# A change to a kernel

A Trainium2 kernel in raw Bass. Each change is traced through the code before it is run; then its result is given, and at the end why.

## The inputs

From the reference program:

~~~python
D_MODEL = 2048
BATCH = 1
SEQ = 1024
DEPTH = 1
CHUNK = 64
N_MEM = 256
EPS = 1e-6
ROPE_THETA = 10000.0
A_HEADS = 16
A_KV_HEADS = 2
A_GROUP = A_HEADS // A_KV_HEADS
A_HEAD_DIM = 64
A_WINDOW = 128
A_WIN_CHUNKS = A_WINDOW // CHUNK
A_WIDTH = A_HEADS * A_HEAD_DIM
B_HEADS = 4
B_NOPE = 128
B_ROPE = 64
B_V = 128
B_Q_RANK = 512
B_KV_RANK = 256
B_WIDTH = B_HEADS * B_V
Q_BLOCK = 128
M_HEADS = 4
M_HEAD_DIM = 128
M_WIDTH = M_HEADS * M_HEAD_DIM
MIX_WIDTH = A_WIDTH + B_WIDTH + M_WIDTH
IN_SPLITS = (A_WIDTH, A_KV_HEADS * A_HEAD_DIM, A_KV_HEADS * A_HEAD_DIM, A_WIDTH,
             B_Q_RANK, B_KV_RANK, B_ROPE, B_WIDTH,
             M_WIDTH, M_WIDTH)
IN_WIDTH = sum(IN_SPLITS)
kernel_name = 'hybrid_swa_mla_memxattn_gated_layer'
_drawn_inputs = setup_inputs
def setup_inputs(seed: int = 0) -> dict:
    key = jax.random.key(seed)
    ks = jax.random.split(key, 24)
    def nrm(k, shape, scale):
        return jax.random.normal(k, shape, dtype=jnp.float32) * scale
    def gain(k, shape):
        return 1.0 + 0.02 * jax.random.normal(k, shape, dtype=jnp.float32)
    x = nrm(ks[0], (BATCH, SEQ, D_MODEL), 1.0)
    mem = nrm(ks[1], (BATCH, N_MEM, D_MODEL), 1.0)
    offset = jax.random.randint(ks[2], (BATCH, 1), 0, 16, dtype=jnp.int32) * CHUNK
    positions = (offset + jnp.arange(SEQ, dtype=jnp.int32)[None, :]).astype(jnp.int32)
    return {
        'x': x,
        'mem': mem,
        'positions': positions,
        'g_in': gain(ks[3], (DEPTH, D_MODEL)),
        'w_in': nrm(ks[4], (DEPTH, D_MODEL, IN_WIDTH), D_MODEL ** -0.5),
        'a_g_q': gain(ks[5], (DEPTH, A_HEAD_DIM)),
        'a_g_k': gain(ks[6], (DEPTH, A_HEAD_DIM)),
        'a_sinks': nrm(ks[7], (DEPTH, A_HEADS), 0.5),
        'b_g_cq': gain(ks[8], (DEPTH, B_Q_RANK)),
        'b_w_q_up': nrm(ks[9], (DEPTH, B_Q_RANK, B_HEADS * (B_NOPE + B_ROPE)), B_Q_RANK ** -0.5),
        'b_g_ckv': gain(ks[10], (DEPTH, B_KV_RANK)),
        'b_w_kv_up': nrm(ks[11], (DEPTH, B_KV_RANK, B_HEADS * (B_NOPE + B_V)), B_KV_RANK ** -0.5),
        'b_g_q_nope': gain(ks[12], (DEPTH, B_NOPE)),
        'b_g_q_rope': gain(ks[13], (DEPTH, B_ROPE)),
        'b_g_k_nope': gain(ks[14], (DEPTH, B_NOPE)),
        'b_g_k_rope': gain(ks[15], (DEPTH, B_ROPE)),
        'm_g_mem': gain(ks[16], (DEPTH, D_MODEL)),
        'm_w_kv': nrm(ks[17], (DEPTH, D_MODEL, 2 * M_WIDTH), D_MODEL ** -0.5),
        'm_g_q': gain(ks[18], (DEPTH, M_HEAD_DIM)),
        'm_g_k': gain(ks[19], (DEPTH, M_HEAD_DIM)),
        'w_o': nrm(ks[20], (DEPTH, MIX_WIDTH, D_MODEL), MIX_WIDTH ** -0.5),
    }
def setup_inputs(seed=0):
    import zlib
    import numpy as np
    out = dict(_drawn_inputs(seed))
    spreads = {}
    factors = {'g_in': 8.0,
     'a_g_q': 8.0,
     'a_g_k': 8.0,
     'a_sinks': 8.0,
     'b_g_cq': 8.0,
     'b_g_ckv': 8.0,
     'b_g_q_nope': 8.0,
     'b_g_q_rope': 8.0,
     'b_g_k_nope': 8.0,
     'b_g_k_rope': 8.0,
     'm_g_mem': 8.0,
     'm_g_q': 8.0,
     'm_g_k': 8.0}
    for name, (base, spread) in spreads.items():
        noise = np.random.default_rng([zlib.crc32(name.encode()), seed]).standard_normal(out[name].shape)
        drawn = base * np.exp(spread * noise) if base else spread * noise
        out[name] = __import__('jax').numpy.asarray(drawn.astype(out[name].dtype))
    for name, factor in factors.items():
        out[name] = (out[name] * factor).astype(out[name].dtype)
    return out
~~~

## The kernel

This version passes the check below. Parts that the changes do not touch are left out, as marked.

~~~python
from contextlib import ExitStack
import concourse.bass as bass
import numpy as np
from concourse import mybir
F32 = mybir.dt.float32
F32R = mybir.dt.float32r
I32 = mybir.dt.int32
# ... lines 8 to 13 stand in the diff
KT = D // P
TT = SEQ // P
HALF = 512
NMEM = 256
CHUNK = 64
NCHUNK = SEQ // CHUNK
AH, AKV, AD = 16, 2, 64
AJ = AH // AKV
BH, BN, BR, BV = 4, 128, 64, 128
BQR, BKVR = 512, 256
MH, MD = 4, 128
EPS = 1e-6
SCALE_A = AD ** -0.5
SCALE_B = (BN + BR) ** -0.5
SCALE_M = MD ** -0.5
BIG = 3.0e38
TWO_PI = 2 * float(np.pi)
# ... lines 31 to 44 left out
SPLIT = 2
def wait(e, sem, value):
    if isinstance(value, int) and value <= 0:
        return
    e.wait_ge(sem, value)
class Steps:
    def __init__(self, engine, sem):
        self.engine, self.sem, self.n = engine, sem, 0
    def did(self, ins):
        ins.then_inc(self.sem, 1)
        self.n = self.n + 1
    def settle(self):
        self.engine.wait_ge(self.sem, self.n)
def pipelined(engine, n, body, steps=(), tail=2):
    before = [s.n for s in steps]
# ... lines 60 to 71 left out
def layer(nc, io):
    with ExitStack() as ctx:
        def sem(name):
            return ctx.enter_context(nc.semaphore(name))
        top = [(nc.sbuf_base + 31) // 32 * 32]
# ... lines 77 to 81 left out
        def at(name, shape, dt, offset):
            return nc.alloc_sbuf_tensor_at(name, shape, dt, offset=offset)
        R0, R1 = region(KT * SEQ * 4), region(KT * SEQ * 4)
        WRAW = region(RAW * 4096)
        WHI, WLO = region(SPLIT * 4096), region(SPLIT * 4096)
# ... lines 87 to 99 left out
        h_lo = at("h_lo", [P, KT, SEQ], F32R, R1)
        x_raw = at("x_raw", [P, KT, SEQ], F32, R1)
        m_hi = at("m_hi", [P, KT, NMEM], F32R, R0)
        m_lo = at("m_lo", [P, KT, NMEM], F32R, R1)
        mem_raw = at("mem_raw", [P, KT, NMEM], F32, R1)
        m_sq = at("m_sq", [P, KT, NMEM], F32, R0 + 16384)
        m_sums = at("m_sums", [P, NMEM], F32, R1 + 20480)
        m_parts = at("m_parts", [P, 4, NMEM], F32, R1 + 16384)
        kr_a = at("kr_a", [BR, SEQ], F32, R0 + 33792)
        kr_b = at("kr_b", [P, TT, 1, BR], F32, R0 + 37888)
        kr_c = at("kr_c", [P, TT, BR], F32, R0 + 39936)
        kr_d = at("kr_d", [P, TT, 2, BR], F32, R0 + 41984)
        kr_t = at("kr_t", [P, TT, 1, 32], F32, R0 + 46080)
        mixed = at("mixed", [P, KT, SEQ], F32, R1)
        w_raw = at("w_raw", [P, RAW, 1024], F32, WRAW)
        w_hi = at("w_hi", [P, SPLIT, 1024], F32R, WHI)
        w_lo = at("w_lo", [P, SPLIT, 1024], F32R, WLO)
        S = at("S", [P, 8, HALF], F32, RS)
        T = at("T", [P, 8, HALF], F32, RT)
# ... lines 119 to 126 stand in the diff
        tab_at = top[0]
        tab = small("tab", [P, 4, TT, 32])
        sumsq = at("sumsq", [P, SEQ], F32, RS)
        sum_row = at("sum_row", [P, SEQ], F32, RS + 4096)
        rs_row_at = top[0]
        rs_row = small("rs_row", [P, SEQ])
        rs_col = small("rs_col", [P, TT])
        ms_col = small("ms_col", [P, 2])
# ... lines 135 to 146 stand in the diff
        mhalf = small("mhalf", [P, 1])
        kmT = at("kmT", [P, MH, NMEM], F32, rs_row_at)
        vM = at("vM", [P, 2, MH * MD], F32, tab_at)
        ss = small("ss", [P, 64])
        rr = small("rr", [P, 64])
        st = small("st", [P, 2, 5, 8])
# ... lines 153 to 160 left out
        ukv_raw = at("ukv_raw", [P, 2, 1024], F32, ukv_raw_at)
        u_in = at("u_in", [P, 2, 768], F32, R1 + 57344)
        put = inside(R1, 16384)
# ... lines 164 to 169 stand in the diff
        a_kn = at("a_kn", [P, TT, P], F32, WHI)
        a_p = at("a_p", [P, 2, 8, P], F32, WHI)
        a_q_at = at("a_q_at", [CHUNK, 2, 4096], F32, RS)
        a_q = a_q_at[:, :, 0:AJ * P]
        a_qT = at("a_qT", [P, 2, AJ, CHUNK], F32, WRAW + 8192)
        a_pT = at("a_pT", [P, 2, 2 * HALF], F32, RS + 8192)
        a_v = small("a_v", [P, 2, P])
        nothing = small("nothing", [P, 1])
        b_p = at("b_p", [P, 2, SEQ], F32, WRAW)
        b_pT = at("b_pT", [P, 2, SEQ], F32, RT + 8192)
        c_km = at("c_km", [P, 2, HALF], F32, WHI + 4096)
        c_q = at("c_q", [P, 2, MH * MD], F32, RS)
        c_qT = at("c_qT", [P, 2, MH, P], F32, RS + 4096)
        c_pT = at("c_pT", [P, 2, 2 * HALF], F32, RS + 8192)
        c_p = at("c_p", [P, 2, MH, NMEM], F32, RT)
        ps = ctx.enter_context(nc.psum_tensor("ps", [P, 8, HALF], F32))
        def scratch(name, shape):
            return nc.dram_tensor(name, shape, F32, kind="Internal").ap()
        kv_s = scratch("kv_s", [SEQ, HALF])
# ... lines 189 to 213 left out
        kr_raw, kr_back, kr_nat, kr_sq, kr_norm, kr_turned, kr_kept = (
            sem("kr_raw"), sem("kr_back"), sem("kr_nat"), sem("kr_sq"), sem("kr_norm"), sem("kr_turned"), sem("kr_kept"))
        uq_loaded, ukv_loaded, up_hi, up_lo = sem("uq_loaded"), sem("ukv_loaded"), sem("up_hi"), sem("up_lo")
        u_loaded = [sem(f"u_loaded{i}") for i in range(2)]
        u_turned, u_chi, u_clo, u_up_q, u_up, u_sq = (
            sem("u_turned"), sem("u_chi"), sem("u_clo"), sem("u_up_q"), sem("u_up"), sem("u_sq"))
        u_q_out, u_kv_out = sem("u_q_out"), sem("u_kv_out")
        u_ms, u_rr, u_done, u_qn, u_kn, u_qr = (
            sem("u_ms"), sem("u_rr"), sem("u_done"), sem("u_qn"), sem("u_kn"), sem("u_qr"))
        u_qn_kept, u_kn_kept, u_qr_kept = sem("u_qn_kept"), sem("u_kn_kept"), sem("u_qr_kept")
        class Attention:
            def __init__(self, b):
                self.q_loaded = [sem(f"{b}_q_loaded{i}") for i in range(2)]
                self.gates_loaded = sem(f"{b}_gates_loaded")
                self.turned, self.qT = sem(f"{b}_turned"), sem(f"{b}_qT")
                self.scored, self.max, self.exp = sem(f"{b}_scored"), sem(f"{b}_max"), sem(f"{b}_exp")
                self.p, self.p_turned, self.pT = sem(f"{b}_p"), sem(f"{b}_p_turned"), sem(f"{b}_pT")
# ... lines 231 to 237 stand in the diff
        N_CONSTS = 4
        block = ctx.enter_context(nc.Block())
        NTOK = G_MEM0
        POST_MEM = NTOK
        NPOST = NTOK + 2
        ROOTS = {G_KV: 24, G_CQ: 8, G_AQ0: 64, G_AQ1: 64, G_MQ: 32}
        OUT_GROUPS = D // HALF
# ... lines 245 to 250 stand in the diff
                if not first:
                    sp.wait_ge(hi_ready, n - (RAW - 1))
                    sp.wait_ge(lo_ready, n - (RAW - 1))
                sp.dma_start(w_raw[:, slot, :], io["w"][n]).then_inc(w_loaded[slot], 16)
            def load_x(k2):
                sp.dma_start(x_raw[:, 2 * k2:2 * k2 + 2, :],
                             io["xT"][2 * k2:2 * k2 + 2].rearrange("k p s -> p k s")).then_inc(x_loaded[k2], 16)
            load_w(0, 0, first=True)
            for k in range(2):
                sp.dma_start(x_raw[:, k, :], io["xT"][k]).then_inc(x0_loaded[k], 16)
# ... lines 261 to 266 left out
            with sp.Fori(1, mid // RAW) as i:
# ... lines 268 to 273 left out
            sp.wait_ge(w_used, CH_KR + 1)
            for t in range(TT):
                if t >= 2:
                    sp.wait_ge(u_turned, t - 1)
                sp.dma_start(u_in[:, t % 2, 0:BQR], cq_s[t * P:(t + 1) * P, :]).then_inc(u_loaded[t % 2], 16)
                sp.dma_start(u_in[:, t % 2, BQR:], kv_s[t * P:(t + 1) * P, 256:]).then_inc(u_loaded[t % 2], 16)
            sp.wait_ge(w_used, CH_OUT)
            sp.wait_ge(t_stored, 16 * NPOST)
            sp.dma_start(a_kn[:], kv_s[:, 0:P].rearrange("(t p) n -> p t n", p=P)).then_inc(kn_loaded, 16)
            sp.dma_start(c_km[:], km_s.rearrange("(t p) n -> p t n", p=P)).then_inc(km_loaded, 16)
            aq = aq_s.rearrange("s a n -> s (a n)")
            def load_q(c, par):
                wait(sp, A.turned, c - 1)
                sp.dma_start(a_q[:, par, :], aq[bass.ds(c * CHUNK, CHUNK), :]).then_inc(A.q_loaded[par], 16)
            def load_v(c, par):
                wait(sp, A.pv, c - 1)
                row = max(c - 1, 0) if isinstance(c, int) else c - 1
                sp.dma_start(a_v[:, par, :], kv_s[bass.ds(row * CHUNK, P), P:2 * P]).then_inc(a_v_loaded[par], 16)
            def load_a(i):
                for par in range(2):
                    c = i * 2 + par
                    load_v(c, par)
                    if below(c + 4, NCHUNK):
                        load_q(c + 4, par)
            load_q(0, 0)
            load_q(1, 1)
            sp.wait_ge(u_done, TT)
            sp.dma_start(vM[:], vm_s.rearrange("(t p) n -> p t n", p=P)).then_inc(vm_loaded, 16)
            load_q(2, 0)
            load_q(3, 1)
            pipelined(sp, NCHUNK // 2, load_a)
            def load_mq(t, par):
                wait(sp, M.turned, t - 1)
                sp.dma_start(c_q[:, par, :], mq_s[bass.ds(t * P, P), :]).then_inc(M.q_loaded[par], 16)
            sp.wait_ge(A.turned, NCHUNK)
            for t in range(6):
                load_mq(t, t % 2)
            sp.wait_ge(B.p_turned, len(BSTEPS))
# ... lines 312 to 325 left out
        def _(pool):
            steps = Steps(pool, pool_sem)
# ... lines 328 to 333 left out
            pool.dma_start(row_gains[:], io["rows"].to_broadcast([P, row_gains.shape[-1]])).then_inc(consts_loaded, 16)
# ... lines 335 to 339 left out
            def rms_col(wave, sums, width, col):
# ... lines 341 to 343 left out
                pool.dma_start(row_s[wave:wave + 1, 0:width], row[0:1, :]).then_inc(row_stored, 16)
# ... lines 345 to 350 left out
                g.tensor_tensor(col[:], col[:], mhalf[:].to_broadcast([P, width // P]), ALU.pow).then_inc(col_ready, 1)
# ... lines 352 to 363 left out
            pool.dma_start(rs_row[:], row_s[2:3, :].to_broadcast([P, SEQ])).then_inc(rs_row_loaded, 16)
            rows = lambda a: a.rearrange("(t p) n -> p t n", p=P)
# ... lines 366 to 395 left out
            for m in range(2):
                pool.wait_ge(t_ready, POST_MEM + m + 1)
                pool.dma_start(rows(km_s if m == 0 else vm_s), T[:, 0:2, :]).then_inc(t_stored, 16)
            for t in range(TT):
                pool.wait_ge(u_ms, t + 1)
                g.tensor_tensor(rr[:, 0:12], ss[:, 0:12], mhalf[:].to_broadcast([P, 12]), ALU.pow).then_inc(u_rr, 1)
            pool.wait_ge(u_up, TT)
            pool.wait_ge(u_done, TT)
            for i in range(NCHUNK // 2):
                wait(pool, A.gates_loaded, 16 * i)
                wait(pool, A.gated, 2 * i - 4)
# ... lines 407 to 409 left out
            for h in range(BH):
                wait(pool, B.gates_loaded, 16 * h)
                pool.wait_ge(A.gated, NCHUNK - 2 * (BH - h))
                pool.dma_start(mixed[:, AJ + h, :], gate_s[AJ + h]).then_inc(B.gates_loaded, 16)
            for i in range(TT // 2):
                wait(pool, M.gates_loaded, 16 * i)
                pool.wait_ge(B.gated, TT * (i + 1) - 1)
# ... lines 417 to 422 left out
            for og in range(OUT_GROUPS + 2):
                if og >= 2:
                    buf = (S, T)[og % 2]
                    parts = 1 if og - 2 < OUT_GROUPS - 1 else 4
                    for part in range(parts):
                        a, b = TT * part // parts, TT * (part + 1) // parts
                        pool.wait_ge(acc_free, TT * (NTOK + og - 2) + b)
                        pool.dma_start(yr[:, a:b, (og - 2) * HALF:(og - 1) * HALF], buf[:, a:b, :]).then_inc(out_stored, 16)
                if og < OUT_GROUPS:
# ... lines 432 to 434 left out
                    pool.dma_start(buf[:], xr[:, :, og * HALF:(og + 1) * HALF]).then_inc(res_loaded[og % 2], 16)
# ... lines 436 to 441 left out
        def _(act):
            a = nc.scalar
            act.dma_start(cols[:], io["cols"]).then_inc(g_loaded, 16)
            def high(n):
                act.wait_ge(w_loaded[n % RAW], 16 * (n // RAW + 1))
                wait(act, w_used, n - SPLIT + 1)
                a.activation(w_hi[:, n % SPLIT, :], w_raw[:, n % RAW, :], ACT.Copy).then_inc(hi_ready, 1)
# ... lines 449 to 453 left out
            for c in range(CPG):
                high(c)
                for k in X_TILES[c]:
                    act.wait_ge(x_loaded[k // 2] if k >= 2 else x0_loaded[k], 16)
                    a.activation(h_hi[:, k, :], x_raw[:, k, :], ACT.Copy, scale=g_x[:, k:k + 1]).then_inc(h_hi_ready, 1)
# ... lines 459 to 462 left out
            def evacuate(group):
                if group == 0:
                    act.wait_ge(col_ready, 1)
                wait(act, t_ready, group)
                for t in range(TT):
# ... lines 468 to 471 left out
                    a.activation(S[:, t, :], ps[:, t, :], ACT.Copy, scale=rs_col[:, t:t + 1]).then_inc(acc_free, 1)
# ... lines 473 to 503 left out
            a.activation(kr_a[:], ps[0:BR, 0:2, :].rearrange("p a n -> p (a n)"), ACT.Copy).then_inc(kr_raw, 1)
# ... lines 505 to 509 left out
            def up_in(t):
                act.wait_ge(u_turned, t + 1)
                wait(act, u_up, t - 1)
                a.activation(c_hi[:, t % 2].rearrange("p k s -> p (k s)"),
                             ps[:, 0:2, :].rearrange("p a n -> p (a n)")[:, 0:768], ACT.Copy).then_inc(u_chi, 1)
# ... lines 515 to 517 left out
            for m in range(2):
# ... lines 519 to 521 left out
                for t in range(2):
                    act.wait_ge(mem_done, m + 1) if t == 0 else act.wait_ge(w_used, CH_MEM + CPG * (m + 1))
                    a.activation(S[:, t, :], ps[:, MEM_BANKS[m][t], :], ACT.Copy, scale=ms_col[:, t:t + 1]
                                 ).then_inc(mem_free, 1)
                if m == 0:
                    act.wait_ge(mem_free, 2)
                    act.wait_ge(t_stored, 16 * NTOK)
                    a.activation(T[:, 0:2, :], S[:, 0:2, :], ACT.Square).then_inc(t_square, 1)
# ... lines 530 to 539 stand in the diff
                    act.wait_ge(ukv_loaded, 32)
                    a.activation(ukv_hi[:], ukv_raw[:], ACT.Copy).then_inc(up_hi, 1)
                    high(n + 7)
                    up_in(0)
            def up_out(t):
# ... lines 545 to 548 left out
                wait(act, u_done, t - 1)
                a.activation(u_out[:, t % 2, 0:768], ps[:, 2:4, :].rearrange("p a n -> p (a n)")[:, 256:1024], ACT.Copy
                             ).then_inc(u_q_out, 1)
                act.wait_ge(u_up, t + 1)
                a.activation(u_out[:, t % 2, 768:1280], ps[:, 4, :], ACT.Copy).then_inc(u_kv_out, 1)
                a.activation(vB[:, t, :], ps[:, 5, :], ACT.Copy).then_inc(u_kv_out, 1)
            def up_square(t):
                wait(act, u_kn, t - 1)
                act.wait_ge(u_q_out, t + 1)
                act.wait_ge(u_kv_out, 2 * (t + 1))
# ... lines 559 to 567 stand in the diff
            def keys_kept():
                act.wait_ge(kn_turned, 1)
                a.activation(a_kT[:], ps[:, 0:2, :].rearrange("p a n -> p (a n)"), ACT.Copy).then_inc(kn_kept, 1)
            def memory_keys_kept():
                act.wait_ge(km_turned, 1)
                a.activation(kmT[:].rearrange("p h s -> p (h s)"), ps[:, 0:2, :].rearrange("p a n -> p (a n)"), ACT.Copy
                             ).then_inc(km_kept, 1)
            banks = lambda a, b: ps[:, a:b, :].rearrange("p a n -> p (a n)")
            def turn_q(at_, c, par):
                act.wait_ge(at_.turned, c + 1)
                wait(act, at_.scored, c - 1)
                qT = a_qT if at_ is A else c_qT
                a.activation(qT[:, par].rearrange("p j s -> p (j s)"), ps[:, 0, :], ACT.Copy).then_inc(at_.qT, 1)
            def exponents(at_, c, par):
                act.wait_ge(at_.max, c + 1)
                wait(act, at_.p_turned, c - 1)
                if at_ is A:
                    a.activation(st[:, par, 4, :], st[:, par, 4, :], ACT.Exp, scale=SCALE_A)
                    for e in range(8):
                        ins = a.activation(a_p[:, par, e, :], ps[:, 2 + 2 * par + e // 4, e % 4 * P:(e % 4 + 1) * P],
# ... lines 588 to 595 stand in the diff
                        ins = a.activation(c_p[:, par, h, :],
                                           ps[:, 2 + 2 * par + h // 2, h % 2 * NMEM:(h % 2 + 1) * NMEM], ACT.Exp,
                                           bias=st[:, par, 1, h:h + 1], scale=SCALE_M, accum_out=st[:, par, 2, h:h + 1])
                ins.then_inc(at_.exp, 1)
            def keep_pT(at_, c, par):
                act.wait_ge(at_.p_turned, c + 1)
                wait(act, at_.pv, c - 1)
                pT = {A: a_pT, B: b_pT, M: c_pT}[at_]
                width = (BSTEPS[c][1] + 1) * P if at_ is B else 2 * HALF
                a.activation(pT[:, par, 0:width], banks(6, 8)[:, 0:width], ACT.Copy).then_inc(at_.pT, 1)
# ... lines 606 to 650 left out
            def high_mixed(k):
                if k == AJ + BH:
                    act.wait_ge(M.gated, TT)
                a.activation(h_hi[:, k, :], mixed[:, k, :], ACT.Copy).then_inc(h_hi_ready, 1)
# ... lines 655 to 668 left out
        def _(dve):
            v = nc.vector
            steps = Steps(dve, dve_sem)
            def do(ins):
                steps.did(ins)
                steps.settle()
            def low(n):
                dve.wait_ge(hi_ready, n + 1)
                wait(dve, w_used, n - SPLIT + 1)
                v.tensor_tensor(w_lo[:, n % SPLIT, :], w_raw[:, n % RAW, :], w_hi[:, n % SPLIT, :].bitcast(F32),
                                ALU.subtract).then_inc(lo_ready, 1)
            dve.wait_ge(g_loaded, 16)
            do(v.memset(sumsq[:], 0.0))
            for c in range(CPG):
                low(c)
                for k in X_TILES[c]:
# ... lines 685 to 690 left out
                    wait(dve, sq_used, k)
                    v.tensor_tensor(sumsq[:], sumsq[:], sq, ALU.add).then_inc(sq_used, 1)
# ... lines 693 to 715 left out
            def rotary(src, dst, n, k, tmp):
                x1, x2 = src[:, :, :, 0:32], src[:, :, :, 32:64]
                d1, d2 = dst[:, :, :, 0:32], dst[:, :, :, 32:64]
# ... lines 719 to 748 left out
            def post(group):
                out = []
                if group == G_KV:
# ... lines 752 to 763 left out
                    out.append(lambda: (dve.wait_ge(trig_ready, 2), tables(g_ak)))
# ... lines 765 to 771 left out
                elif group in (G_AQ0, G_AQ1):
# ... lines 773 to 784 left out
                    d1, d2 = heads(T[:])[:, :, :, 0:32], heads(T[:])[:, :, :, 32:64]
# ... lines 786 to 793 left out
                elif group in (G_CQ, G_MQ):
                    n, width, gain = (TT, BQR, g_cq) if group == G_CQ else (4 * TT, MD, g_mq)
# ... lines 796 to 855 left out
            v.tensor_reduce(m_sums[:], m_parts[:].rearrange("p q s -> p s q"), X, ALU.add).then_inc(sum_ready, 1)
            for c in range(1, CPG):
                low(CH_MEM + c)
                if c == 2:
                    dve.wait_ge(kr_back, 1)
                    v.tensor_tensor(kr_b[:, :, 0, :], ps[:, 2, :].rearrange("p (t d) -> p t d", t=TT),
                                    rs_col[:].unsqueeze(2).to_broadcast([P, TT, BR]), ALU.mult).then_inc(kr_nat, 1)
                    tables(g_kr)
                if c == 3:
                    dve.wait_ge(kr_sq, 1)
                    mean_squares([(kr_c[:], 0, 8, BR)])
                if c == 5:
                    rooted()
                    do(v.tensor_tensor(kr_b[:, :, 0, :], kr_b[:, :, 0, :],
                                       rr[:, 0:8].unsqueeze(2).to_broadcast([P, TT, BR]), ALU.mult))
                if c in (6, 7):
                    for k in range(3 * c - 18, 3 * c - 15):
                        rotary(kr_b[:], kr_d[:, :, 0:1, :], 1, k, kr_t[:])
            n = CH_MEM + CPG
# ... lines 875 to 883 stand in the diff
                                ps[:, 0:2, :].rearrange("p a n -> p (a n)")[:, 0:768],
                                c_hi[:, t % 2].rearrange("p k s -> p (k s)").bitcast(F32), ALU.subtract
                                ).then_inc(u_clo, 1)
            low(n + 2)
            low(n + 3)
            heads = lambda a: a[:, 0:2, :].rearrange("p t (h d) -> p (t h) d", d=MD)
            dve.wait_ge(t_square, NTOK + 1)
            mean_squares([(heads(T), 0, 8, MD)])
            low(n + 4)
            rooted()
            do(v.tensor_tensor(heads(S), heads(S), rr[:, 0:8].unsqueeze(2).to_broadcast([P, 8, MD]), ALU.mult))
            v.tensor_tensor(heads(T), heads(S), g_mk.unsqueeze(1).to_broadcast([P, 8, MD]), ALU.mult
# ... lines 896 to 899 left out
            v.tensor_tensor(uq_lo[:], uq_raw[:], uq_hi[:].bitcast(F32), ALU.subtract).then_inc(up_lo, 1)
# ... lines 901 to 903 left out
            v.tensor_tensor(ukv_lo[:], ukv_raw[:], ukv_hi[:].bitcast(F32), ALU.subtract).then_inc(up_lo, 1)
# ... lines 905 to 908 left out
            def up_squares(t):
                rope, nope = u_fin[:, t % 2, 0:256], u_fin[:, t % 2, 256:1280]
                dve.wait_ge(u_sq, t + 1)
                wait(dve, u_rr, t)
                steps.did(v.tensor_reduce(ss[:, 0:8], nope.rearrange("p (h d) -> p h d", d=BN), X, ALU.add))
                steps.did(v.tensor_reduce(ss[:, 8:12], rope.rearrange("p (h d) -> p h d", d=BR), X, ALU.add))
                steps.settle()
                steps.did(v.tensor_scalar(ss[:, 0:8], ss[:, 0:8], 1.0 / BN, EPS, ALU.mult, ALU.add))
                steps.settle()
                v.tensor_scalar(ss[:, 8:12], ss[:, 8:12], 1.0 / BR, EPS, ALU.mult, ALU.add).then_inc(u_ms, 1)
            def up_norm(t):
                nope = lambda a: a[:, t % 2, 256:1280].rearrange("p (h d) -> p h d", d=BN)
                rope = lambda a: a[:, t % 2, 0:256].rearrange("p (h d) -> p h d", d=BR)
                dve.wait_ge(u_rr, t + 1)
                steps.did(v.tensor_tensor(rope(u_out), rope(u_out), rr[:, 8:12].unsqueeze(2).to_broadcast([P, 4, BR]),
                                          ALU.mult))
                steps.did(v.tensor_tensor(nope(u_fin), nope(u_out), rr[:, 0:8].unsqueeze(2).to_broadcast([P, 8, BN]),
                                          ALU.mult))
                steps.settle()
                x1, x2 = rope(u_out)[:, :, 0:32], rope(u_out)[:, :, 32:64]
                d1, d2 = rope(u_fin)[:, :, 0:32], rope(u_fin)[:, :, 32:64]
                table = lambda i: tab[:, i, t, :].unsqueeze(1).to_broadcast([P, BH, 32])
                steps.did(v.tensor_tensor(d1, x1, table(0), ALU.mult))
                steps.did(v.tensor_tensor(u_tmp[:, 0], x2, table(1), ALU.mult))
# ... lines 933 to 940 stand in the diff
                                g_kn, None, ALU.mult).then_inc(u_kn_kept, 1)
            do(v.tensor_scalar(sinks[:], sinks[:], 1.0 / SCALE_A, None, ALU.mult))
            def maximum(at_, c, par, first=False):
                dve.wait_ge(at_.scored, c + 1)
                if at_ is A:
                    ins = a_maxima(par, first)
                elif at_ is B:
# ... lines 948 to 951 left out
            def normalise(at_, c, par):
                dve.wait_ge(at_.exp, c + 1)
                ins = a_normal(par) if at_ is A else b_normal(c) if at_ is B else m_normal(par)
                ins.then_inc(at_.p, 1)
            def gate(at_, c, par, pair):
                dve.wait_ge(at_.pv, c + 1)
                dve.wait_ge(at_.gates_loaded, pair * 16 + 16)
# ... lines 959 to 983 left out
            def a_maxima(par, first=False):
                sc = ps[:, 2 + 2 * par:4 + 2 * par, :].rearrange("p a (g k) -> p (a g) k", k=P)
                if first:
                    do(v.memset(sc[:, :, CHUNK:P], -BIG))
                do(v.tensor_reduce(st[:, par, 0, :], sc, X, ALU.max))
                do(v.tensor_tensor(st[:, par, 0, :], st[:, par, 0, :], sinks[:], ALU.max))
                steps.did(v.tensor_tensor(st[:, par, 4, :], sinks[:], st[:, par, 0, :], ALU.subtract))
                return v.tensor_scalar(st[:, par, 1, :], st[:, par, 0, :], -SCALE_A, None, ALU.mult)
            def a_normal(par):
                do(v.tensor_tensor(st[:, par, 2, :], st[:, par, 2, :], st[:, par, 4, :], ALU.add))
                do(v.reciprocal(st[:, par, 3, :], st[:, par, 2, :]))
                return v.tensor_tensor(a_p[:, par], a_p[:, par], st[:, par, 3, :].unsqueeze(2).to_broadcast([P, 8, P]),
# ... lines 996 to 1005 stand in the diff
                width, par = (t + 1) * P, s % 2
                do(v.reciprocal(st[:, par, 3, 0:1], st[:, par, 2, 0:1]))
                return v.tensor_scalar(b_p[:, par, 0:width], b_p[:, par, 0:width], st[:, par, 3, 0:1], None, ALU.mult)
            def m_maxima(par):
                sc = ps[:, 2 + 2 * par:4 + 2 * par, :].rearrange("p a (g k) -> p (a g) k", k=NMEM)
                do(v.tensor_reduce(st[:, par, 0, 0:MH], sc, X, ALU.max))
                return v.tensor_scalar(st[:, par, 1, 0:MH], st[:, par, 0, 0:MH], -SCALE_M, None, ALU.mult)
            def m_normal(par):
                do(v.reciprocal(st[:, par, 3, 0:MH], st[:, par, 2, 0:MH]))
                return v.tensor_tensor(c_p[:, par], c_p[:, par], st[:, par, 3, 0:MH].unsqueeze(2)
                                       .to_broadcast([P, MH, NMEM]), ALU.mult)
# ... lines 1017 to 1053 left out
            def add_residual(og):
                buf = (S, T)[og % 2]
                dve.wait_ge(res_loaded[og % 2], 16 * (og // 2 + 1))
                for t in range(TT):
# ... lines 1058 to 1061 left out
                    v.tensor_tensor(buf[:, t, :], ps[:, t, :], buf[:, t, :], ALU.add).then_inc(acc_free, 1)
# ... lines 1063 to 1072 left out
        def _(pe):
            mm = nc.tensor.matmul
# ... lines 1075 to 1078 left out
            def token_group(g, n0, tok_parts=None, gates=False, slot0=0):
                for c in range(CPG):
                    slot, n = (slot0 + c) % SPLIT, n0 + c
                    pe.wait_ge(lo_ready, n + 1)
                    for kk in range(2):
# ... lines 1084 to 1086 left out
                        for b in range(8):
                            if k == 0:
                                wait(pe, acc_free, g * 8 + (b - 7))
# ... lines 1090 to 1120 left out
            turn = nc.tensor.transpose
            def up_in(t):
                pe.wait_ge(u_loaded[t % 2], 32 * (t // 2 + 1))
                wait(pe, u_clo, t)
# ... lines 1125 to 1127 left out
            for m in range(2):
                for c in range(CPG):
                    n = CH_MEM + CPG * m + c
                    pe.wait_ge(lo_ready, n + 1)
                    for kk in range(2):
# ... lines 1133 to 1135 left out
                        for t in range(2):
                            if k == 0:
                                pe.wait_ge(acc_free, 8 * NTOK)
                                wait(pe, kr_nat, m)
# ... lines 1140 to 1145 left out
                    if (m, c) == (0, 1):
                        pe.wait_ge(pool_consts, 1)
                        pe.wait_ge(kr_raw, 1)
                        for t in range(TT):
                            ins = turn(ps[:, 2, t * BR:(t + 1) * BR], kr_a[:, t * P:(t + 1) * P], ident[0:BR, 0:BR])
# ... lines 1151 to 1153 left out
                    if (m, c) == (1, 3):
                        pe.wait_ge(kr_norm, 1)
                        for t in range(TT):
                            ins = turn(ps[:, 3 + t // 4, t % 4 * P:(t % 4 + 1) * P],
                                       kr_d[:, t].rearrange("p a d -> p (a d)"), ident[:])
                        ins.then_inc(kr_turned, 1)
            def up(t):
# ... lines 1161 to 1171 stand in the diff
                ins.then_inc(u_up_q, 1)
                wait(pe, u_kv_out, 2 * t)
                for k in range(2):
                    for bank, a, b in ((4, 0, 512), (5, 512, 1024)):
                        ins = three(ps[:, bank, :], hi[:, 4 + k, :], lo[:, 4 + k, :], ukv_hi[:, k, a:b],
# ... lines 1177 to 1189 stand in the diff
                    ins = turn(ps[:, 6, h * P:(h + 1) * P], fin[:, 256 + h * P:256 + (h + 1) * P], ident[:])
                ins.then_inc(u_qn, 1)
                wait(pe, u_kn_kept, t)
                for h in range(BH):
                    ins = turn(ps[:, 7, h * P:(h + 1) * P], fin[:, 768 + h * P:768 + (h + 1) * P], ident[:])
                ins.then_inc(u_kn, 1)
            def turn_q(at_, par):
                q, n = (a_q, CHUNK) if at_ is A else (c_q, P)
                for j in range(HALF // n):
                    ins = turn(ps[:, 0, j * n:(j + 1) * n], q[:, par, j * P:(j + 1) * P], ident[0:n, 0:n])
                ins.then_inc(at_.turned, 1)
            def queries_ready(at_, c, par, pair):
                pe.wait_ge(at_.q_loaded[par], pair * 16 + 16)
                wait(pe, at_.qT, c)
            def scores_ready(at_, c):
                if at_ is not B:
                    pe.wait_ge(at_.qT, c + 1)
                wait(pe, at_.exp, c - 1)
            def score(at_, c, par):
                bank = 2 + 2 * par
                if at_ is A:
                    keys = slice(max(c - 1, 0) * CHUNK, max(c - 1, 0) * CHUNK + P)
                    for jp in range(AJ // 2):
                        for g in range(AKV):
                            rows = slice(64 * g, 64 * g + 64)
                            ins = mm(ps[:, bank + g, jp * P:(jp + 1) * P],
                                     a_qT[rows, par, 2 * jp:2 * jp + 2, :].rearrange("p j s -> p (j s)"),
# ... lines 1217 to 1228 stand in the diff
                                 start=True, stop=True)
                ins.then_inc(at_.scored, 1)
            def turn_p(at_, c, par):
                pe.wait_ge(at_.p, c + 1)
                wait(pe, at_.pT, c)
                to = lambda k: ps[:, 6 + k // 4, k % 4 * P:(k % 4 + 1) * P]
                if at_ is A:
                    for g in range(AKV):
                        for jp in range(AJ // 2):
                            ins = turn(to(4 * g + jp), a_p[:, par, 4 * g + jp, :], ident[:])
                elif at_ is B:
                    for k in range(BSTEPS[c][1] + 1):
                        ins = turn(to(k), b_p[:, par, k * P:(k + 1) * P], ident[:])
                else:
                    for kb in range(2):
                        for h in range(MH):
                            ins = turn(to(4 * kb + h), c_p[:, par, h, kb * P:(kb + 1) * P], ident[:])
                ins.then_inc(at_.p_turned, 1)
            def value(at_, c, par, pair):
                pe.wait_ge(at_.pT, c + 1)
                wait(pe, at_.gated, c)
                if at_ is A:
                    pe.wait_ge(a_v_loaded[par], pair * 16 + 16)
                    for g in range(AKV):
                        ins = mm(ps[64 * g:64 * g + 64, 1, :], a_v[:, par, 64 * g:64 * g + 64],
                                 a_pT[:, par, g * HALF:(g + 1) * HALF], start=True, stop=True)
                elif at_ is B:
                    h, t = BSTEPS[c]
                    for k in range(t + 1):
                        ins = mm(ps[:, 1, 0:P], vB[:, k, h * BV:(h + 1) * BV], b_pT[:, par, k * P:(k + 1) * P],
                                 start=(k == 0), stop=(k == t))
                else:
                    for h in range(MH):
                        for kb in range(2):
                            k = kb * HALF + h * P
                            ins = mm(ps[:, 1, h * P:(h + 1) * P], vM[:, kb, h * MD:(h + 1) * MD], c_pT[:, par, k:k + P],
                                     start=(kb == 0), stop=(kb == 1))
                ins.then_inc(at_.pv, 1)
            def begin(at_, last, n_last, k):
                if k >= 1:
                    pe.wait_ge(last.exp, n_last - 2 + k)
                    scores_ready(at_, k - 1)
                    score(at_, k - 1, k - 1)
                if at_ is not B:
                    queries_ready(at_, k, k % 2, k // 2)
                    turn_q(at_, k % 2)
            def tiles_of(at_, n, before=None, after=None):
                def body(i):
                    for par in range(2):
# ... lines 1278 to 1287 left out
                        if isinstance(c, int) and c == 0:
                            if before:
                                value(*before)
                        else:
                            if isinstance(c, int) and c == 1 and before:
# ... lines 1293 to 1296 left out
            for step in range(TT + 3):
                if 1 <= step < TT:
                    up_in(step)
                if 0 <= step - 1 < TT:
                    up(step - 1)
                if step == TT + 2:
# ... lines 1303 to 1309 stand in the diff
                        scores_ready(A, c)
                        score(A, c, c)
                if step >= 3:
                    up_back(step - 3)
                if step == TT:
                    pe.wait_ge(kn_loaded, 16)
                    pe.wait_ge(u_clo, TT)
                    for t in range(TT):
                        ins = turn(ps[:, t // 4, t % 4 * P:(t % 4 + 1) * P], a_kn[:, t, :], ident[:])
                    ins.then_inc(kn_turned, 1)
                if step == TT + 1:
                    pe.wait_ge(km_loaded, 16)
                    pe.wait_ge(kn_kept, 1)
                    for h in range(MH):
                        for t in range(2):
                            k = 2 * h + t
                            ins = turn(ps[:, k // 4, k % 4 * P:(k % 4 + 1) * P], c_km[:, t, h * P:(h + 1) * P], ident[:])
                    ins.then_inc(km_turned, 1)
            pe.wait_ge(u_qn_kept, TT)
            pe.wait_ge(u_kn_kept, TT)
# ... lines 1330 to 1357 left out
def kernel(x, mem, positions, g_in, w_in, a_g_q, a_g_k, a_sinks, b_g_cq, b_w_q_up, b_g_ckv, b_w_kv_up, b_g_q_nope,
# ... lines 1359 to 1370 left out
    def chunks(a):
        a = a.reshape(CPG, 2, P, -1, HALF)
        return a.transpose(3, 0, 2, 1, 4).reshape(-1, P, 2 * HALF)
    front = np.concatenate([ak, av, ckv, cq, paired(aq), mq, paired(ag), bg, mg], 1)
    stream = np.concatenate([
        chunks(front),
        kr.reshape(KT, P, BR).transpose(1, 0, 2).reshape(1, P, KT * BR),
# ... lines 1378 to 1381 left out
    q_up = f(b_w_q_up)[0].reshape(BQR, BH, BN + BR)
    q_up = np.concatenate([q_up[:, :, :BN].reshape(BQR, -1), q_up[:, :, BN:].reshape(BQR, -1)], 1)
    kv_up = f(b_w_kv_up)[0].reshape(BKVR, BH, BN + BV)
    kv_up = np.concatenate([kv_up[:, :, :BN].reshape(BKVR, -1), kv_up[:, :, BN:].reshape(BKVR, -1)], 1)
    arrays = {
        "w": stream, "xT": tiles(x0.T), "memT": tiles(mem0.T), "x": x0,
        "w_q_up": tiles(q_up), "w_kv_up": tiles(kv_up),
        "positions": f(positions)[0].reshape(TT, P).T.astype(np.int32),
# ... lines 1390 to 1396 stand in the diff
    nc = bacc.Bacc("TRN2", target_bir_lowering=False, num_devices=1)
    sent, io = {}, {}
    for name, a in arrays.items():
        a = np.ascontiguousarray(a)
        sent[f"in_{name}"] = a
        io[name] = nc.dram_tensor(f"in_{name}", a.shape, mybir.dt.from_np(a.dtype), kind="ExternalInput").ap()
    io["y"] = nc.dram_tensor("out_y", (SEQ, D), F32, kind="ExternalOutput").ap()
    layer(nc, io)
    r = run_bass_kernel_spmd(nc, [sent], core_ids=[0])
    return r.results[0]["out_y"].reshape(1, SEQ, D)
~~~

## The check

Each version is built for the chip and then run in the instruction-level simulator with its race detector on. The run must end, and the outputs must be finite and agree with the reference within bounds. A version can fail by a data race, a semaphore race, a deadlock, NaN or inf, wrong values, a read of memory that it has not written, or a refusal by the build. The simulator fills memory that was never written with NaN and refuses most reads of bytes that still belong to an earlier tile.

## Change 1, to the kernel above

~~~diff
--- before.py
+++ after.py
@@ -8,6 +8,7 @@
 ALU = mybir.AluOpType
 ACT = mybir.ActivationFunctionType
 X = mybir.AxisListType.X
+XY = mybir.AxisListType.XY
 P = 128
 D = 2048
 SEQ = 1024
@@ -119,8 +120,7 @@
         qnT = at("qnT", [P, BH, SEQ], F32, R0)
         knT = at("knT", [P, BH, SEQ], F32, R0 + 16384)
         vB = at("vB", [P, TT, BH * BV], F32, R0 + 32768)
-        qrT = at("qrT", [P, BH // 2, SEQ], F32, R0 + 49152)
-        krT = at("krT", [P, 2, SEQ], F32, R0 + 57344)
+        qrT = at("qrT", [P, BH, SEQ], F32, R0 + 49152)
         ident = small("ident", [P, P])
         cos = small("cos", [P, TT, 32])
         sin = small("sin", [P, TT, 32])
@@ -135,12 +135,14 @@
         cols = small("cols", [P, 2 * KT + 2])
         g_x, g_mem = cols[:, 0:KT], cols[:, KT:2 * KT]
         g_qn, g_kn = cols[:, 2 * KT:2 * KT + 1], cols[:, 2 * KT + 1:2 * KT + 2]
-        row_names = (("a_g_q", AD), ("a_g_k", AD), ("b_g_cq", BQR), ("b_g_ckv", BKVR), ("b_g_q_rope", BR),
-                     ("b_g_k_rope", BR), ("m_g_q", MD), ("m_g_k", MD), ("invf", 32))
+        row_names = (("a_g_q", AD), ("a_g_k", AD), ("b_g_cq", BQR), ("b_g_ckv", BKVR), ("m_g_q", MD), ("b_g_q_rope", BR),
+                     ("b_g_k_rope", BR), ("m_g_k", MD), ("invf", 32))
+        row_gains_at = top[0]
         row_gains = small("row_gains", [P, sum(n for _, n in row_names)])
         ends = np.cumsum([n for _, n in row_names])
-        g_aq, g_ak, g_cq, g_ckv, g_qr, g_kr, g_mq, g_mk, invf = (
+        g_aq, g_ak, g_cq, g_ckv, g_mq, g_qr, g_kr, g_mk, invf = (
             row_gains[:, int(e) - n:int(e)] for e, (_, n) in zip(ends, row_names))
+        krT = at("krT", [P, SEQ], F32, row_gains_at)
         sinks = small("sinks", [P, AJ])
         posi = small("posi", [P, TT], I32)
         pos = small("pos", [P, TT])
@@ -164,6 +166,7 @@
         c_hi = put("c_hi", [P, 2, 6, P], F32R)
         c_lo = put("c_lo", [P, 2, 6, P], F32R)
         u_tmp = put("u_tmp", [P, 2, 4, 32])
+        u_twice = at("u_twice", [P, 2, BH, P], F32, WLO + 4096)
         u_out = at("u_out", [P, 2, 1280], F32, RS + 4096)
         u_fin = at("u_fin", [P, 2, 1280], F32, RT + 4096)
         a_kT = at("a_kT", [P, SEQ], F32, WLO)
@@ -231,7 +234,7 @@
                 self.pv, self.gated = sem(f"{b}_pv"), sem(f"{b}_gated")
         A, B, M = Attention("a"), Attention("b"), Attention("m")
         a_v_loaded = [sem(f"a_v_loaded{i}") for i in range(2)]
-        kn_loaded, kn_turned, kn_kept, zeroed = sem("kn_loaded"), sem("kn_turned"), sem("kn_kept"), sem("zeroed")
+        kn_loaded, kn_turned, kn_kept = sem("kn_loaded"), sem("kn_turned"), sem("kn_kept")
         km_loaded, vm_loaded, km_turned, km_kept = sem("km_loaded"), sem("vm_loaded"), sem("km_turned"), sem("km_kept")
         res_loaded = [sem(f"res_loaded{i}") for i in range(2)]
         out_stored = sem("out_stored")
@@ -245,6 +248,8 @@
         X_TILES = ((0, 1), (2, 3), (4, 5, 6), (7, 8, 9), (10, 11, 12), (13, 14, 15), (), ())
         MEM_BANKS = ((5, 6), (7, 2))
         BSTEPS = [(h, t) for h in range(BH) for t in range(TT)]
+        def rotary_place(t, o):
+            return (1, 256 * o) if t == TT - 1 else ((2, 0), (1, 256))[o]
         @block.sync
         def _(sp):
             def load_w(n, slot, first=False):
@@ -530,10 +535,7 @@
                     for k in range(n + 3, n + 6):
                         high(k)
                     act.wait_ge(kr_turned, 1)
-                    act.wait_ge(zeroed, 2)
-                    for g in range(2):
-                        rows = slice(64 * g, 64 * g + 64)
-                        a.activation(krT[rows, g, :], ps[rows, 3:5, :].rearrange("p a n -> p (a n)"), ACT.Copy).then_inc(kr_kept, 1)
+                    a.activation(krT[:], ps[:, 3:5, :].rearrange("p a n -> p (a n)"), ACT.Copy).then_inc(kr_kept, 1)
                     act.wait_ge(uq_loaded, 32)
                     a.activation(uq_hi[:], uq_raw[:], ACT.Copy).then_inc(up_hi, 1)
                     high(n + 6)
@@ -559,9 +561,11 @@
                 a.activation(u_fin[:, t % 2], u_out[:, t % 2], ACT.Square).then_inc(u_sq, 1)
             def up_keep(t):
                 act.wait_ge(u_qr, t + 1)
-                a.activation(qrT[:, :, t * P:(t + 1) * P],
-                             ps[:, 2 if t < TT - 1 else 1, 0:256].rearrange("p (h s) -> p h s", h=2), ACT.Copy
-                             ).then_inc(u_qr_kept, 1)
+                for o in range(2):
+                    bank, at_ = rotary_place(t, o)
+                    a.activation(qrT[:, 2 * o:2 * o + 2, t * P:(t + 1) * P],
+                                 ps[:, bank, at_:at_ + 256].rearrange("p (h s) -> p h s", h=2), ACT.Copy
+                                 ).then_inc(u_qr_kept, 1)
                 act.wait_ge(u_qn, t + 1)
                 a.activation(qnT[:, :, t * P:(t + 1) * P], ps[:, 6, :].rearrange("p (h s) -> p h s", h=BH), ACT.Copy,
                              scale=g_qn).then_inc(u_qn_kept, 1)
@@ -588,8 +592,9 @@
                                            ACT.Exp, bias=st[:, par, 1, e:e + 1], scale=SCALE_A,
                                            accum_out=st[:, par, 2, e:e + 1])
                 elif at_ is B:
-                    width = (BSTEPS[c][1] + 1) * P
-                    ins = a.activation(b_p[:, par, 0:width], banks(2 + 2 * par, 4 + 2 * par)[:, 0:width], ACT.Exp,
+                    w = (BSTEPS[c][1] + 1) * CHUNK
+                    ins = a.activation(b_p[:, par, 0:2 * w].rearrange("p (o k) -> p o k", o=2),
+                                       ps[:, 2 + 2 * par:4 + 2 * par, 0:w], ACT.Exp,
                                        bias=st[:, par, 1, 0:1], scale=SCALE_B, accum_out=st[:, par, 2, 0:1])
                 else:
                     for h in range(MH):
@@ -875,9 +880,6 @@
             low(n)
             v.tensor_copy(kr_d[:, :, 1:2, :], kr_d[:, :, 0:1, :]).then_inc(kr_norm, 1)
             low(n + 1)
-            for g in range(2):
-                rows = slice(64 - 64 * g, 128 - 64 * g)
-                v.memset(krT[rows, g, :], 0.0).then_inc(zeroed, 1)
             def up_in(t):
                 dve.wait_ge(u_chi, t + 1)
                 v.tensor_tensor(c_lo[:, t % 2].rearrange("p k s -> p (k s)"),
@@ -933,8 +935,10 @@
                 steps.did(v.tensor_tensor(d2, x2, table(2), ALU.mult))
                 steps.did(v.tensor_tensor(u_tmp[:, 1], x1, table(3), ALU.mult))
                 steps.settle()
-                steps.did(v.tensor_tensor(d1, d1, u_tmp[:, 0], ALU.subtract))
-                v.tensor_tensor(d2, d2, u_tmp[:, 1], ALU.add).then_inc(u_done, 1)
+                both = u_twice[:, t % 2].rearrange("p h (o d) -> p h o d", o=2)
+                pair = lambda a: a.unsqueeze(2).to_broadcast([P, BH, 2, 32])
+                steps.did(v.tensor_tensor(both[:, :, :, 0:32], pair(d1), pair(u_tmp[:, 0]), ALU.subtract))
+                v.tensor_tensor(both[:, :, :, 32:64], pair(d2), pair(u_tmp[:, 1]), ALU.add).then_inc(u_done, 1)
             def up_keep(t):
                 dve.wait_ge(u_kn, t + 1)
                 v.tensor_scalar(knT[:, :, t * P:(t + 1) * P], ps[:, 7, :].rearrange("p (h s) -> p h s", h=BH),
@@ -996,10 +1000,10 @@
                                        ALU.mult)
             def b_max(s):
                 h, t = BSTEPS[s]
-                width, par = (t + 1) * P, s % 2
-                sc = ps[:, 2 + 2 * par:4 + 2 * par, :].rearrange("p a n -> p (a n)")
-                do(v.memset(sc[0:CHUNK, width - CHUNK:width], -BIG))
-                do(v.tensor_reduce(st[:, par, 0, 0:1], sc[:, 0:width], X, ALU.max))
+                w, par = (t + 1) * CHUNK, s % 2
+                sc = ps[:, 2 + 2 * par:4 + 2 * par, 0:w]
+                do(v.memset(sc[0:CHUNK, 1, w - CHUNK:w], -BIG))
+                do(v.tensor_reduce(st[:, par, 0, 0:1], sc, XY, ALU.max))
                 return v.tensor_scalar(st[:, par, 1, 0:1], st[:, par, 0, 0:1], -SCALE_B, None, ALU.mult)
             def b_normal(s):
                 h, t = BSTEPS[s]
@@ -1161,11 +1165,11 @@
                 hi, lo = c_hi[:, t % 2], c_lo[:, t % 2]
                 pe.wait_ge(u_clo, t + 1)
                 if t == 0:
-                    pe.wait_ge(kr_kept, 2)
+                    pe.wait_ge(kr_kept, 1)
                     pe.wait_ge(up_lo, 2)
                     pe.wait_ge(mem_free, 4)
                 wait(pe, u_q_out, t)
-                wait(pe, u_qr_kept, t - 2)
+                wait(pe, u_qr_kept, 2 * (t - 2))
                 for k in range(4):
                     for out, a, b in ((ps[:, 3, :], 0, 512), (ps[:, 2, 256:512], 512, 768)):
                         ins = three(out, hi[:, k, :], lo[:, k, :], uq_hi[:, k, a:b], uq_lo[:, k, a:b], k == 0, k == 3)
@@ -1177,13 +1181,13 @@
                                     ukv_lo[:, k, a:b], k == 0, k == 1)
                 ins.then_inc(u_up, 1)
             def up_back(t):
-                rotary_bank = 2 if t < TT - 1 else 1
-                fin = u_fin[:, t % 2]
+                fin, fin2 = u_fin[:, t % 2], u_twice[:, t % 2]
                 pe.wait_ge(u_done, t + 1)
-                wait(pe, u_qr_kept, t)
+                wait(pe, u_qr_kept, 2 * t)
                 wait(pe, u_q_out, min(t + 3, TT))
-                for h in range(2):
-                    ins = turn(ps[:, rotary_bank, h * P:(h + 1) * P], fin[:, h * P:(h + 1) * P], ident[:])
+                for h in range(BH):
+                    bank, at_ = rotary_place(t, h // 2)
+                    ins = turn(ps[:, bank, at_ + h % 2 * P:at_ + (h % 2 + 1) * P], fin2[:, h], ident[:])
                 ins.then_inc(u_qr, 1)
                 wait(pe, u_qn_kept, t)
                 for h in range(BH):
@@ -1217,12 +1221,13 @@
                                      a_kT[rows, keys], start=True, stop=True)
                 elif at_ is B:
                     h, t = BSTEPS[c]
-                    q, width = slice(t * P, (t + 1) * P), (t + 1) * P
-                    for a in range(0, width, HALF):
-                        b = min(width, a + HALF)
-                        out = ps[:, bank + a // HALF, 0:b - a]
-                        mm(out, qnT[:, h, q], knT[:, h, a:b], start=True, stop=False)
-                        ins = mm(out, qrT[:, h // 2, q], krT[:, h % 2, a:b], start=False, stop=True)
+                    q, w = slice(t * P, (t + 1) * P), (t + 1) * CHUNK
+                    for o in range(2):
+                        mm(ps[:, bank + o, 0:w], qnT[:, h, q], knT[:, h, o * w:(o + 1) * w], start=True, stop=False)
+                    for o in range(2):
+                        rows = slice(64 * o, 64 * o + 64)
+                        ins = mm(ps[:, bank + o, 0:w], qrT[rows, h, q], krT[rows, o * w:(o + 1) * w],
+                                 start=False, stop=True)
                 else:
                     for h in range(MH):
                         ins = mm(ps[:, bank + h // 2, h % 2 * NMEM:(h % 2 + 1) * NMEM], c_qT[:, par, h, :], kmT[:, h, :],
@@ -1303,7 +1308,7 @@
                     pe.wait_ge(km_kept, 1)
                     pe.wait_ge(u_q_out, TT)
                     pe.wait_ge(u_kv_out, 2 * TT)
-                    pe.wait_ge(u_qr_kept, TT - 1)
+                    pe.wait_ge(u_qr_kept, 2 * (TT - 1))
                     for c in range(2):
                         queries_ready(A, c, c, 0)
                         turn_q(A, c)
@@ -1390,7 +1395,7 @@
         "sinks": f(a_sinks)[0].reshape(AKV, AJ // 2, 2).transpose(2, 0, 1).reshape(2, AJ),
         "cols": np.concatenate([f(g_in)[0].reshape(KT, P).T, f(m_g_mem)[0].reshape(KT, P).T, f(b_g_q_nope).T,
                                 f(b_g_k_nope).T], 1),
-        "rows": np.concatenate([f(a_g_q), f(a_g_k), f(b_g_cq), f(b_g_ckv), f(b_g_q_rope), f(b_g_k_rope), f(m_g_q),
+        "rows": np.concatenate([f(a_g_q), f(a_g_k), f(b_g_cq), f(b_g_ckv), f(m_g_q), f(b_g_q_rope), f(b_g_k_rope),
                                 f(m_g_k), (10000.0 ** (-np.arange(0, AD, 2, dtype=np.float64) / AD)
                                            ).astype(np.float32)[None]], 1),
     }
~~~

### Trace

1. Hunks in order.
 - `XY` is added.
 - `qrT` becomes `[P, BH, SEQ]` at R0+49152, and the old `krT` at R0+57344 goes.
 - `row_names` is reordered, and `krT` becomes `[P, SEQ]` over `row_gains`.
 - `u_twice` is placed at WLO+4096.
 - Semaphore `zeroed` is removed.
 - `rotary_place` puts query rotary halves in banks 2 and 1, or both in bank 1 for t=7.
 - ACT writes `krT` with one copy, so `kr_kept` counts 1.
 - ACT `up_keep` makes two copies per t, so `u_qr_kept` counts 2 per t.
 - ACT's B exponent and DVE's `b_max` read scores split over two banks.
 - DVE loses the `krT` memsets, and `up_norm` writes `u_twice`.
 - PE waits are rescaled, `up_back` turns four heads, and B scores use 64-row halves.
 - The host `rows` array is reordered.

2. Space. `qrT` takes 4*1024*4 = 16384 bytes, so R0+49152 ends at 65536, exactly KT*SEQ*4. `krT` takes 4096 bytes over the first 1024 floats of `row_gains`: 64+64+512+256+128 = 1024. It therefore covers g_aq, g_ak, g_cq, g_ckv and g_mq. g_qr, g_kr, g_mk and invf lie beyond it, which matters because the late `g_mk` read remains intact. The host order matches the new names. The covered gains are token-group gains whose DVE posts belong before the memory work, and `krT` is written after `kr_turned`, downstream of DVE's `kr_norm`. Some post call sites are left out, but nothing printed contradicts this.

3. Does `u_twice` collide with `w_lo` or `a_kT`? It takes 2*4*128*4 = 4096 bytes and fills slot 1 of `w_lo`; `a_kT` fills slot 0. The first `up_norm` waits `u_rr`, which follows `u_ms`, `u_sq` and `u_up`. PE issues `up(0)` after the memory matmuls, and the Trainium skill states that MATMULs start and complete in program order, so the last weights have been read. Reuse by t+2 is closed by `wait(act, u_kn, t - 1)` in `up_square`: for t+2 it asks for t+1, after the whole of `up_back(t)`.

4. Operands of `up_norm`. `both` is [P,4,2,64]; `pair(d1)` has free strides 64, 0, 1. That is three free dimensions, matching the existing four-dimensional rotary views. `steps.settle()` stands before the two final operations. `u_twice[:, t%2]` then carries each head twice, so a transpose puts the rotary query on rows 0:64 and again on 64:128. The shapes are sound.

5. B scores. At t=0, w=64: bank 0 holds keys 0:64 and bank 1 of the pair holds keys 64:128; the mask hits `sc[0:CHUNK, 1, 0:64]`, keys 64:128. At t=3, w=256; at t=7, w=512, one full bank each. The `krT` rows for o=0 and o=1 are both written by the full-partition copy, since `kr_d` duplicates its second half. The two row-half matmuls go to different banks. `b_p` regroups as `(o k)` with k=w, so key order is kept for `turn_p`. This closes.

6. Counts. `up(t)` waits 2*(t-2), `up_back(t)` waits 2*t, and the A start waits 2*(TT-1)=14. With two increments per t these are the old meanings. `kr_kept` is 1 and `zeroed` has no remaining printed waiter.

7. Bank 1 is new for t<7. Is columns 256:512 free? `up_in` uses `ps[:, 0:2]` columns 0:768, that is bank 0 and bank 1 columns 0:256. The bytes are disjoint during ordinary trips. Bank sharing is another matter: after `up_back(0)` in step 3, PE goes on to `up_in(4)`, which writes bank 1 columns 0:256, while ACT's `up_keep(0)` reads bank 1 columns 256:512. The printed waits of `up_in` are `u_loaded` and `wait(pe, u_clo, t)`, u_clo at 4; DVE's read for t=3 does not depend on `u_qr`. Lines 1125 to 1127 are left out, so a further wait there cannot be excluded. The Trainium skill's PSUM page says a TensorE write and a ScalarE read of one bank and quadrant collide even at disjoint columns. The old bank 2 was guarded both ways by `u_q_out` and `u_qr_kept`.

8. Step TT = 8, all lines printed. PE runs `up(7)`, then `up_back(5)`. `rotary_place(5, 1)` is (1, 256), so heads 2 and 3 are turned into bank 1 columns 256:384 and 384:512, and `u_qr` reaches 6. The same `up_back(5)` then waits `u_qn_kept` 5 and `u_kn_kept` 5, both met by tile 4's keeps. Straight after comes `if step == TT`: waits `kn_loaded` 16 and `u_clo` 8, then
 `turn(ps[:, t // 4, t % 4 * P:(t % 4 + 1) * P], a_kn[:, t, :], ident[:])`.
 For t=6 and 7 this writes bank 1 columns 256:384 and 384:512, the very bytes of the rotary queries.

9. Does any wait make ACT's `up_keep(5)` finish first? `up_keep(5)` reads bank 1 columns 256:512 only after `u_qr` is 6, from the same `up_back(5)`, and reports through `u_qr_kept` 12. The next PE wait for 12 is in `up_back(6)`, step 9, after the key turns. `u_clo` 8 was already required by `up(7)` earlier in step 8. `kn_loaded` is a DMA whose issue depends on `w_used` and `t_stored`, and on SP it comes after the `u_in` loads, whose last wait is `u_turned` 6; none depends on `up_keep(5)`. So PE's overwrite and ACT's read are unordered. No placement of the calls in ACT's left-out loop can create an order, because PE waits for nothing that ACT does after that `u_qr`.

10. Step 9 repeats the pattern. `up_back(6)` writes bank 1 columns 256:512 before PE waits `kn_kept`, while ACT's `keys_kept` reads banks 0 and 1 whole. Whether `u_qr_kept` 12 covers that read depends on ACT's unseen order. The memory-key turns k=6 and 7 then write the same columns, with no direct wait for `u_qr_kept` 14. For t=7 both halves use bank 1, and `up_back(7)` comes after A's start block in step 10; that block's `km_kept` wait clears the memory keys.

11. Weighing. Layout, shapes, the split scores and the counts close. Step 9's missing order is certain: the key transposes can overwrite query rotary bytes in bank 1 before or during ACT's copy. The possible bank conflict of step 7 may be met earlier, at the first trips, and belongs to the same class. Corrupted `qrT` values could follow, but the race detector sees the unordered pair first. The forecast is a data race on PSUM bank 1.

Verdict before the run: it fails with a data race (chance of passing: 5 in 100).

### Result

The version failed with a data race.

~~~text
PsumBankConflict: PSUM bank conflict (core 0): PE WRITE(ps) and the earlier DVE READ(ps) both use PSUM bank 1, partitions 0-31, and nothing orders them: the earlier instruction is DVE instruction #294 and engine PE is only synchronized with DVE instructions through #289.
Prior Instruction I-2402 : DVE TensorTensor wait:S[u_chi]>=4 out=[dt.float32r@c_lo_102_set+768:[[1536, 128], [1, 768]]] in=[dt.float32@ps_set:[[4096, 128], [1, 768]], dt.float32@c_hi_101_set+768:[[1536, 128], [1, 768]]] op=AluOpType.subtract  update:S[u_clo]++1
Current Instruction I-5236 :  PE Matmult out=[dt.float32@ps_set+768:[[4096, 128], [1, 128]]] in=[dt.float32@ident_73_set:[[128, 128], [1, 128]], dt.float32@u_twice_104_set+256:[[1024, 128], [1, 128]]] start_tensor_calc=True stop_tensor_calc=True is_transpose=True tile_size=(128, 128) tile_position=(0, 0) 
~~~

## Trying a fix

The PE write is `up_back(0)` turning head 2: source `u_twice`+256, target `ps`+768, bank 1 column 256. The DVE read is `up_in(3)` (`u_chi` 4, slot 1), reading banks 0 and 1. In step 3 PE issues `up_in(3)`, `up(2)`, `up_back(0)`; the last waits for `u_done` 1, not `u_clo` 4. Disjoint columns still share a bank. The culprit is `(1, 256)` in `rotary_place`, which also causes the clashes of steps 7 to 10. A repair must keep rotary turns before the last tile out of bank 1. `up_back(t)` already waits for `u_q_out` `min(t + 3, TT)`, so bank 2 is wholly evacuated, and `up(t+3)` waits for `u_qr_kept` 2*(t+1) before refilling it. All four heads fit bank 2 without new waits, whose safety would rest on left-out loops.

~~~diff
--- before.py
+++ after.py
@@ -250,5 +250,5 @@
         BSTEPS = [(h, t) for h in range(BH) for t in range(TT)]
         def rotary_place(t, o):
-            return (1, 256 * o) if t == TT - 1 else ((2, 0), (1, 256))[o]
+            return (1 if t == TT - 1 else 2), 256 * o
         @block.sync
         def _(sp):
~~~

Four 128-column turns fill bank 2 exactly, after its projection was read and before `up(t+3)` may write it. Tiles 5 and 6 are separated by `u_qr_kept` 12, and A's first scores wait for 14. The last tile keeps bank 1 after `km_kept`, and its copies precede `u_qn_kept` 8. No count changes and no wait is added. The remaining risk is a fault hidden so far, in the B row halves or the reused gain bytes; a pass is likely. Chance of passing: 86 in 100.

The patched version passed the check.

The run confirms that bank 2 holds all four heads under the printed waits and that B's row halves and the reused gain bytes pass; the patched version was not run on a chip. The patch cures the fault and keeps the duplicated layout, with no added wait. "A repair must keep rotary turns before the last tile out of bank 1" is too strong: waits in both directions could also order that bank, if the left-out loops allow them.

## Why change 1 failed

The deciding rule is the Trainium skill's PSUM page: two engines must be kept apart by bank and quadrant, so disjoint columns give no protection.

Before the change, the rotary turns of every tile but the last went to bank 2. There `u_q_out` and `u_qr_kept` ordered them against the projection in the other half. Bank 1 received a rotary turn only for tile 7, when `up(7)` had already waited for `u_clo` 8 and the memory keys had been kept.

A chip would be exposed too: by that page a TensorE write overlapping a VectorE read in one bank and quadrant raises `PSUM_COLLISION` and mostly corrupts the read. Not run on a chip.

The trace in hindsight. The class was right, but the reported pair was not the one the trace relied on. Step 7 decided it partly: it saw bank 1 shared with `up_in`, yet tested only PE's `up_in(4)` against ACT's `up_keep(0)`, not `up_back(0)` against DVE's tile 3 read.

Step 11 leaned on the key turns of step 9, but the check stopped at step 3 on tile 0's turn. Its remark that a bank conflict may be met earlier, at the first trips, holds, though for another pair than the one step 7 named.

Steps 8 and 9 recount correctly: no printed wait reaches `u_qr_kept` 12 before the key turns. That overwrite was not reached in the failing run, and the patched version lacks it, since tile 5 goes to bank 2. Step 7 rested partly on left-out `up_in` lines, and step 10 on ACT's unseen order. The results settle neither.

To carry over. When a change moves a PE output into spare columns of a PSUM bank, list every access that another engine makes to that bank × quadrant, read or write, and find the wait that orders the new output against each one before it and each one after it.
